# A change to a kernel

A Trainium2 kernel in raw Bass. Each change is traced through the code before it is run; then its result is given, and at the end why.

## The inputs

From the reference program:

~~~python
D_MODEL = 1024
BATCH = 1
SEQ = 128
DEPTH = 2
DEC_BATCH = 1
DEC_SEQ = 512
PAST_LEN = 128
GRID_W = 64
EPS = 1e-6
CONV_W = 512
CONV_K = 3
GLA_HEADS = 4
GLA_DK = 128
GLA_DV = 128
GLA_QK_W = GLA_HEADS * GLA_DK
GLA_W = GLA_HEADS * GLA_DV
GLA_RANK = 16
GLA_TAU = 16.0
GLA_CHUNK = 64
ATT_HEADS = 8
ATT_KV_HEADS = 2
ATT_GROUP = ATT_HEADS // ATT_KV_HEADS
HEAD_DIM = 64
ATT_W = ATT_HEADS * HEAD_DIM
KV_W = ATT_KV_HEADS * HEAD_DIM
WINDOW = 128
BLOCK = 128
ROPE_THETA = 10000.0
N_BRANCH = 3
BRANCH_W = 512
N_EXPERT_GROUPS = 4
EXPERTS_PER_GROUP = 4
N_EXPERTS = N_EXPERT_GROUPS * EXPERTS_PER_GROUP
TOP_K = 2
D_EXPERT = 256
SPLITS = (CONV_W, CONV_W, CONV_W, GLA_QK_W, GLA_QK_W, GLA_W, GLA_W, GLA_RANK, GLA_RANK, ATT_W, KV_W, KV_W, D_MODEL, D_MODEL, D_MODEL)
N_IN = sum(SPLITS)
NEG_INF = -1e30
kernel_name = "hybrid_diffusion_prefix_step"
_drawn_inputs = setup_inputs
def setup_inputs(seed: int = 0) -> dict:
    key = jax.random.key(seed)
    ks = jax.random.split(key, 27)
    D = D_MODEL
    def nrm(i, shape, scale):
        return jax.random.normal(ks[i], shape, jnp.float32) * scale
    return {
        "x_prompt": nrm(0, (BATCH, SEQ, D), 1.0),
        "x_sample": nrm(1, (DEC_BATCH, DEC_SEQ, D), 1.0),
        "state_gla": nrm(2, (DEC_BATCH, DEPTH, 2, GLA_HEADS, GLA_DK, GLA_DV), 0.5),
        "cache_k": nrm(3, (DEC_BATCH, DEPTH, PAST_LEN, ATT_KV_HEADS, HEAD_DIM), 1.0),
        "cache_v": nrm(4, (DEC_BATCH, DEPTH, PAST_LEN, ATT_KV_HEADS, HEAD_DIM), 1.0),
        "c": nrm(5, (DEC_BATCH, D), 1.0),
        "c_ctx": nrm(6, (D,), 1.0),
        "w_ada": nrm(7, (DEPTH, D, 6 * D), 0.5 * D ** -0.5),
        "b_ada": nrm(8, (DEPTH, 6 * D), 0.02),
        "norm1_g": 1.0 + nrm(9, (DEPTH, D), 0.02),
        "norm2_g": 1.0 + nrm(10, (DEPTH, D), 0.02),
        "w_in": nrm(11, (DEPTH, D, N_IN), D ** -0.5),
        "conv_w": nrm(12, (DEPTH, CONV_K, CONV_W), CONV_K ** -0.5),
        "gla_w_gate": nrm(13, (DEPTH, 2, GLA_RANK, GLA_QK_W), GLA_RANK ** -0.5),
        "gla_b_gate": 1.0 + nrm(14, (DEPTH, 2, GLA_QK_W), 0.5),
        "gla_norm_g": 1.0 + nrm(15, (DEPTH, GLA_W), 0.02),
        "attn_sink": nrm(16, (DEPTH, ATT_HEADS), 0.5),
        "w_branch": nrm(17, (DEPTH, N_BRANCH, BRANCH_W, D), BRANCH_W ** -0.5),
        "w_out": nrm(18, (DEPTH, D, D), D ** -0.5),
        "w_route_group": nrm(19, (DEPTH, D, N_EXPERT_GROUPS), D ** -0.5),
        "b_route_group": nrm(20, (DEPTH, N_EXPERT_GROUPS), 0.01),
        "w_route_expert": nrm(21, (DEPTH, D, N_EXPERTS), D ** -0.5),
        "b_route_expert": nrm(22, (DEPTH, N_EXPERTS), 0.01),
        "w_exp_gate": nrm(23, (DEPTH, N_EXPERTS, D, D_EXPERT), D ** -0.5),
        "w_exp_up": nrm(24, (DEPTH, N_EXPERTS, D, D_EXPERT), D ** -0.5),
        "w_exp_down": nrm(25, (DEPTH, N_EXPERTS, D_EXPERT, D), D_EXPERT ** -0.5),
        "final_norm_g": 1.0 + nrm(26, (D,), 0.02),
    }
def setup_inputs(seed=0):
    import zlib
    import numpy as np
    out = dict(_drawn_inputs(seed))
    spreads = {}
    factors = {'state_gla': 8.0,
     'cache_k': 3.459,
     'cache_v': 3.142,
     'norm2_g': 3.519,
     'gla_norm_g': 5.393,
     'attn_sink': 8.0,
     'b_route_group': 8.0,
     'b_route_expert': 8.0,
     'final_norm_g': 2.796}
    for name, (base, spread) in spreads.items():
        noise = np.random.default_rng([zlib.crc32(name.encode()), seed]).standard_normal(out[name].shape)
        drawn = base * np.exp(spread * noise) if base else spread * noise
        out[name] = jnp.asarray(drawn.astype(out[name].dtype))
    for name, factor in factors.items():
        out[name] = (out[name] * factor).astype(out[name].dtype)
    return out
~~~

## The kernel

This version passes the check below. Parts that the changes do not touch are left out, as marked.

~~~python
from contextlib import ExitStack
import numpy as np
import concourse.bass as bass
import concourse.mybir as mybir
F32 = mybir.dt.float32
F32R = mybir.dt.float32r
I32 = mybir.dt.int32
BF16 = mybir.dt.bfloat16
U32 = mybir.dt.uint32
ALU = mybir.AluOpType
ACT = mybir.ActivationFunctionType
AX = mybir.AxisListType
P = 128
DEPTH, D = 2, 1024
KC = D // P
SAMPLE, PROMPT = 512, 128
TOK = SAMPLE + PROMPT
TILES = TOK // P
# ... lines 19 to 36 left out
SET = 1
SPLITS = (CONV_W, CONV_W, CONV_W, HEADS * DK, HEADS * DK, HEADS * DV, HEADS * DV, RANK, RANK, AH * HD, KVH * HD, KVH * HD, D, D, D)
# ... lines 39 to 68 left out
def layer_items(l):
# ... lines 70 to 79 left out
    if l + 1 < DEPTH:
# ... lines 81 to 92 left out
ITEMS = [layer_items(l) for l in range(DEPTH)]
# ... lines 94 to 110 left out
for _name, _n in (("ident", P), ("rot", P), ("iota", P), ("strip", 4 * P), ("fwd", CHUNK),
# ... lines 112 to 119 left out
def shape_constants():
# ... lines 121 to 125 left out
    put("ident", np.eye(P))
# ... lines 127 to 147 left out
    put("tokid", np.stack([np.broadcast_to(r[:, None], (P, TILES)), np.broadcast_to(P * np.arange(TILES), (P, TILES))], -1).reshape(P, 2 * TILES))
# ... lines 149 to 160 left out
def build(nc, a, out_yp, out_ys, out_st, out_ck, out_cv):
    with ExitStack() as ctx:
        ctx.enter_context(nc.allow_non_contiguous_dma(reason="small vectors, one element per partition"))
        sems = []
        def sem(name):
            sems.append(ctx.enter_context(nc.semaphore(name)))
            return sems[-1]
# ... lines 168 to 171 left out
        def at(name, shape, dt, offset):
            return nc.alloc_sbuf_tensor_at(name, shape, dt, offset=offset)
# ... lines 174 to 179 left out
        ROW = 4 * TOK
        o_ht = room(2 * KC * ROW)
        o_yhi = room(12 * ROW)
        o_ylo = room(12 * ROW)
        o_w = room(2 * KC * ROW + 64)
# ... lines 185 to 200 left out
        info = own("info", [P, 2 * DEPTH + 2], I32)
# ... lines 202 to 205 left out
        ident, rot, iota, strip = (C(n) for n in ("ident", "rot", "iota", "strip"))
        tri_in = at("tri_in", [P, 2 * P], F32, o_ht)
        crow = at("crow", [2 * KC, P], F32, o_ht + 16 * P)
        eps = C("cst")[:, 0:1]
        one = C("cst")[:, 1:2]
        hT_hi = at("hT_hi", [P, KC, TOK], F32R, o_ht)
        hT_lo = at("hT_lo", [P, KC, TOK], F32R, o_ht + KC * ROW)
        yT_hi = at("yT_hi", [P, 12, TOK], F32R, o_yhi)
        yT_lo = at("yT_lo", [P, 12, TOK], F32R, o_ylo)
        zT_hi = at("zT_hi", [P, KC, TOK], F32R, o_w)
        zT_lo = at("zT_lo", [P, KC, TOK], F32R, o_w + KC * ROW)
        x = at("x", [P, TILES, D], F32, o_yhi)
        gt = at("gt", [P, 2, D], F32, o_yhi + 8 * ROW)
        raw_more = at("raw_more", [P, EXU - RAW, 1024], F32, o_ylo)
        modA = at("modA", [P, 2, D], F32, o_ylo)
        modB = at("modB", [P, 2, D], F32, o_ylo + 8192)
        hbuf = at("hbuf", [P, 2, D], F32, o_ylo + 16384)
        junk = at("junk", [P, D], F32, o_ylo + 24576)
        mrow = at("mrow", [P, 512], F32, o_m + 8192)
# ... lines 225 to 231 stand in the diff
        En = at("En", [P, 2, TOK], F32, o_w + 6 * ROW)
        asum = at("asum", [P, TILES, P], F32, o_w + 7 * ROW)
        osq = at("osq", [P, TILES, DV], F32, o_w + 6 * ROW)
        tv = at("tv", [P, TILES, P], F32, o_w + 8 * ROW)
        zb = at("zb", [P, 2, TOK], F32, o_w + 9 * ROW)
        sp_ = at("sp_", [P, 2, TOK], F32, o_w + 11 * ROW)
        E_ = at("E_", [P, 2, TOK], F32, o_w + 13 * ROW)
        upad = at("upad", [P, TOK + 4], F32, o_w + 15 * ROW)
        qs = at("qs", [P, TOK], F32, o_yhi + 7 * ROW)
        ks = at("ks", [P, TOK], F32, o_ylo + 7 * ROW)
        NST = SCH + 2
        st = [at("st0", [P, NST, DV], F32, o_yhi + 8 * ROW), at("st1", [P, NST, DV], F32, o_ylo + 8 * ROW)]
        attm = [at("attm0", [P, TILES, P], F32, o_yhi + 10 * ROW), at("attm1", [P, TILES, P], F32, o_ylo + 10 * ROW)]
        rgT = at("rgT", [P, TOK], F32, o_yhi + 11 * ROW)
        yb = at("yb", [P, TILES, DV], F32, o_ylo + 11 * ROW)
        tvT = at("tvT", [P, TOK], F32, o_ylo + 11 * ROW)
# ... lines 248 to 259 left out
        s_sb = at("s_sb", [P, 2, TILES, 4 * P], F32, o_w)
        tv_end = o_w + 9 * ROW
# ... lines 262 to 267 left out
        assert tv_end + KCOLS * 4 + 4096 + 4 * ROW <= o_w + 16 * ROW
        sg = at("sg", [P, 2, TOK], F32, o_m)
        zacc = at("zacc", [P, TOK], F32, o_m + 2 * ROW)
        zA = at("zA", [P, TOK], F32, o_m + 4 * ROW)
        h2T = at("h2T", [P, 2, KC, P], F32, o_ht)
        lgT = at("lgT", [P, TILES, P], F32, o_ht + 12288)
# ... lines 274 to 280 stand in the diff
        Hq = at("Hq", [P, TILES * NE, 8], BF16, o_ht + 21504)
        Lm = at("Lm", [P, TILES * NE, 16], BF16, o_ht + 22784)
        blk = at("blk", [P, NE, 16], F32, o_ht + 25344)
        vals = at("vals", [P, 1, 16], F32, o_ht + 26368)
        spr = at("spr", [P, 8, 16], F32, o_ht + 26432)
        slot_tab = at("slot_tab", [P, NE * 16 + P + NE], F32, o_m + 4 * ROW)
        block_m, spread_m, expert_m = slot_tab[:, 0:NE * 16], slot_tab[:, NE * 16:NE * 16 + P], slot_tab[:, NE * 16 + P:]
        xT_hi = at("xT_hi", [P, 2, KC, SLOTS], F32R, o_w)
        xT_lo = at("xT_lo", [P, 2, KC, SLOTS], F32R, o_w + 8192)
        hidT_hi = at("hidT_hi", [P, 2, 2, SLOTS], F32R, o_w + 16384)
        hidT_lo = at("hidT_lo", [P, 2, 2, SLOTS], F32R, o_w + 18432)
        hid = at("hid", [P, 2, FE], F32, o_w + 20480)
        hg = at("hg", [P, 2, FE], F32, o_w + 22528)
        yo = at("yo", [P, 2, D], F32, o_w + 24576)
# ... lines 295 to 340 left out
        ss, sd, rstd = small[:, 0:5], small[:, 5:10], small[:, 10:15]
# ... lines 342 to 344 left out
        ps = ctx.enter_context(nc.psum_tensor("ps", [P, 8, 512], F32))
        psf = ps[:, :, :].rearrange("p b c -> p (b c)")
        def pair(i, n=TOK, m=P):
            return psf[0:m, 1024 * i:1024 * i + n]
# ... lines 349 to 357 left out
        mod_d = nc.dram_tensor("mod_scratch", (2, ADA_BLOCKS, D), F32, kind="Internal").ap()
        x_d = nc.dram_tensor("x_scratch", (TOK, D), F32, kind="Internal").ap()
        h2_d = nc.dram_tensor("h2_scratch", (TOK, D), F32, kind="Internal").ap()
        zA_d = nc.dram_tensor("merge_scratch", (KC * P, TOK), F32, kind="Internal").ap()
        ye_d = nc.dram_tensor("expert_scratch", (ROUNDS * NE * SLOTS, D), F32, kind="Internal").ap()
        s_held = {e.engine: sem(f"held_{i}") for i, e in enumerate((nc.sync, nc.gpsimd, nc.scalar, nc.vector, nc.tensor))}
# ... lines 364 to 370 stand in the diff
        s_raw = [sem(f"raw_loaded{i}") for i in range(RAW)]
        s_rawx = [sem(f"raw_expert_loaded{i}") for i in range(EXU)]
        s_lay, s_lay2, s_lay3 = sem("layer_rows_loaded"), sem("layer_consts_loaded"), sem("rope_table_loaded")
# ... lines 374 to 377 left out
        s_sd, s_h, s_hps, s_hhi, s_hT = sem("norm_root"), sem("h_ready"), sem("h_transposed"), sem("hT_hi_ready"), sem("hT_ready")
# ... lines 379 to 407 left out
        s_yg = [gather_sem(f"token_rows_loaded{i}") for i in range(TILES)]
        r_first = sem("first_row_weighed")
        r_added = [sem(f"experts_added{i}") for i in range(TILES)]
        s_fy = sem("final_ready")
        s_fg, s_out, s_sto = sem("final_gain_loaded"), sem("outputs_stored"), sem("states_stored")
# ... lines 413 to 478 left out
        def rounds_before(eng, l):
# ... lines 480 to 482 left out
            return eng.value_load(info[0:1, ds(l * 2, 1)], min_val=1, max_val=5 * DEPTH)
# ... lines 484 to 497 left out
        def _(sp):
# ... lines 499 to 512 left out
            def load_ada(item):
                _, l, b, k = item
                j = SLOT[item]
                sp.dma_start(raw_slot(j), w_ada_u[ds(l * D + k * P, P), b * D:(b + 1) * D]).then_inc(raw_landed(j), 16)
# ... lines 517 to 522 left out
            def load_small(l):
# ... lines 524 to 530 left out
                sp.dma_start(sink[:, :], a["attn_sink"][ds(l, 1), :].broadcast_to([P, AH])).then_inc(s_lay2, 16)
# ... lines 532 to 535 left out
                sp.dma_start(b_rt[:, 0:NG], a["b_route_group"][ds(l, 1), :].broadcast_to([P, NG])).then_inc(s_lay2, 16)
                sp.dma_start(b_rt[:, NG:], a["b_route_expert"][ds(l, 1), :].broadcast_to([P, NE])).then_inc(s_lay2, 16)
# ... lines 538 to 567 left out
            for l in range(DEPTH):
                if l:
                    done = rounds_before(sp, l)
                for i, item in enumerate(ITEMS[l]):
# ... lines 572 to 574 left out
                        sp.wait_ge(r_lo, SET + (EXU if i < NEXT_V else RAW) + done * ROUND_UNITS - NEXT_V + i + 1)
                        hold(sp)
                    if l and i == 0:
# ... lines 578 to 584 stand in the diff
                        load_rows(item[1], item[2], raw_slot(SLOT[item]), raw_landed(SLOT[item]))
                    else:
                        load_unit(l, item[2])
# ... lines 588 to 593 left out
                    if l == 0 and 0 <= i - CLEAR_AT < CLEARS:
                        n = (ROUNDS - 1) * NE * SLOTS // CLEARS
                        sp.dma_start(ye_d[NE * SLOTS + (i - CLEAR_AT) * n:NE * SLOTS + (i - CLEAR_AT + 1) * n, :].rearrange("(b r) d -> b (r d)", r=8),
                                     a["zeros"].rearrange("(o r) n -> o (r n)", o=1).broadcast_to([n // 8, 8 * D])).then_inc(s_clear, 16)
                if l + 1 < DEPTH:
                    sp.wait_ge(s_sd, SET + (l + 1) * 2 * TILES)
                    load_rows(l + 1, 0, junk, s_rows)
                sp.wait_ge(s_info, SET + l + 1)
                done = rounds_before(sp, l)
                now = rounds_now(sp, l)
# ... lines 604 to 609 stand in the diff
                    sp.wait_ge(r_lo, SET + EXU + g)
                    hold(sp)
                    def load(turn, j, e, q):
# ... lines 613 to 631 left out
                    def epilogue():
                        for q in (4, 5):
                            load(NE // 2 - 1, 6 + q, NE - 1, q)
                        for j in range(NEXT_V):
                            sp.wait_ge(r_lo, SET + g + NE // 2 * EXU + RAW + j + 1)
                            if l + 1 < DEPTH:
                                for kk in range(2):
                                    sp.dma_start(raw[:, j, 512 * kk:512 * kk + 512].rearrange("p (k n) -> p k n", k=1),
                                                 w_in_u[:, ds((l + 1) * KC + 2 * j + kk, 1), C_GV:C_GV + 512]).then_inc(s_rawx[j], 16)
                            else:
# ... lines 642 to 650 stand in the diff
                sp.dma_start(dst, x[:, t, :]).then_inc(s_out, 16)
            sp.wait_ge(s_out, SET + 16 * (TILES + 2 * DEPTH))
            sp.wait_ge(s_sto, SET + 16 * 2 * HEADS * DEPTH)
        @block.gpsimd
        def _(pool):
# ... lines 656 to 671 left out
            for l in range(DEPTH):
# ... lines 673 to 703 left out
                for t in range(TILES):
                    for k in range(2):
                        hold(pool)
                        nc.gpsimd.indirect_dma_start(
                            out=yg[t][:, k, :], out_offset=None, in_=ye_d,
                            in_offset=bass.IndirectOffsetOnAxis(ap=pos[:, k, t:t + 1].bitcast(U32), axis=0)).then_inc(s_yg[t], 16)
        @block.scalar
        def _(act):
            set_semaphores(act, 2)
            A = nc.scalar.activation
            xs = a["x_sample"].rearrange("b (t p) d -> p (b t) d", p=P)
            act.wait_ge(s_c0, SET + 32)
            A(crow[:, :], crow[:, :], ACT.Silu).then_inc(s_cond, 1)
            act.wait_ge(s_const, SET + 32)
            def root(t, done_):
                act.drain()
                A(junk[:, :], x[:, t, :], ACT.Square, accum_out=ss[:, t:t + 1])
                act.drain()
                A(sd[:, t:t + 1], ss[:, t:t + 1], ACT.Sqrt, bias=eps, scale=1.0 / D).then_inc(done_, 1)
            def weigh_first(l, t):
                act.wait_ge(s_yg[t], 32 * l)
                A(yg[t][:, 0, :], yg[t][:, 0, :], ACT.Copy, scale=wt1[:, t, :]).then_inc(r_first, 1)
# ... lines 726 to 730 left out
            def load_mod(dst, b, loaded):
                for g in range(2):
                    act.dma_start(dst[:, g, :], mod_d[g:g + 1, b, :].broadcast_to([P, D])).then_inc(loaded, 16)
            act.drain()
            A(g_ln[:, 0:1], eps, ACT.Sqrt)
            for l in range(DEPTH):
                def first_root(t):
                    if l:
                        act.wait_ge(r_added[t], SET + l)
# ... lines 740 to 745 stand in the diff
                    if t >= 2:
                        act.wait_ge(s_hT, SET + l * TILES + t - 1)
                    act.wait_ge(s_hps, SET + l * 2 * TILES + t + 1)
                    g = 0 if t < PT else 1
                    for k in range(KC // 2):
                        A(hbuf[:, t % 2, k * P:(k + 1) * P], pair(2 + t % 2, 1024)[:, k * P:(k + 1) * P], ACT.Identity,
                          bias=modT[:, k // 4, k % 4, g:g + 1], scale=modT[:, 2 + k // 4, k % 4, g:g + 1])
# ... lines 753 to 759 left out
                if l:
                    weigh_first(l, 0)
# ... lines 762 to 770 stand in the diff
                    act.wait_ge(s_hb, SET + l * TILES + t + 1)
                    nc.scalar.copy(hT_hi[:, :, t * P:(t + 1) * P], hbuf[:, t % 2, :].rearrange("p (k n) -> p k n", k=KC)).then_inc(s_hhi, 1)
                    if t + ahead < TILES:
# ... lines 774 to 779 stand in the diff
                        for d in range(2):
                            act.dma_start(w_gate[2 * RANK * d:2 * RANK * d + RANK, :], a["gla_w_gate"].rearrange(
                                "l d r n -> (l d r) n")[ds(l * 2 * RANK + d * RANK, RANK), :]).then_inc(s_lay2, 16)
# ... lines 783 to 799 left out
                def gla_softplus(h):
                    hh = l * HEADS + h
                    for d in range(2):
                        act.wait_ge(s_gzb, SET + hh * 2 + d + 1)
                        A(sp_[:, d, :], zb[:, d, :], ACT.Abs)
                    act.drain()
                    for d in range(2):
                        A(sp_[:, d, :], sp_[:, d, :], ACT.Exp, scale=-1.0)
                    act.drain()
                    for d in range(2):
                        A(sp_[:, d, :], sp_[:, d, :], ACT.Ln, bias=one).then_inc(s_gsp, 1)
                def gla_exps(h):
                    hh = l * HEADS + h
                    for d in range(2):
                        act.wait_ge(s_gcb, SET + hh * 2 + d + 1)
                        A(E_[:, d, :], cb[:, d, :], ACT.Exp, scale=1.0 / TAU)
                        A(En[:, d, :], cb[:, d, :], ACT.Exp, scale=-1.0 / TAU).then_inc(s_gE, 1)
                def gla_q(h):
# ... lines 818 to 820 left out
                    A(in_two(qs[:, :]), two(3), ACT.Copy, scale=float(DK) ** -0.5).then_inc(s_gqk, 1)
# ... lines 822 to 826 left out
                def gla_r(h):
# ... lines 828 to 830 left out
                    A(in_two(rgT[:, :]), two(3), ACT.Silu).then_inc(s_r, 1)
# ... lines 832 to 845 left out
                for h in range(HEADS):
# ... lines 847 to 858 left out
                    A(osq[:, :, :], pair(2).rearrange("p (t n) -> p t n", n=DV), ACT.Square).then_inc(s_gsq, 1)
                    act.wait_ge(s_gss, SET + hh + 1)
                    A(g_ln, g_ss, ACT.Ln, bias=eps, scale=1.0 / DV)
                    act.drain()
                    A(g_rs, g_ln, ACT.Exp, scale=-0.5).then_inc(s_grs, 1)
# ... lines 864 to 898 left out
                def gate_a(n, banks=3):
# ... lines 900 to 904 left out
                    A(in_two(sgA[:, :]), two(banks), ACT.Sigmoid).then_inc(s_sigA, 1)
# ... lines 906 to 908 left out
                def exps(p, b):
# ... lines 910 to 912 left out
                    for i in range(KVH):
                        j, hd = KVH * b + i, HEAD_OF[KVH * p + i]
                        A(s_sb[:, i, b, lo_:hi_], s_sb[:, i, b, lo_:hi_], ACT.Exp, bias=a_nm[:, j:j + 1], accum_out=a_rs[:, j:j + 1])
                        ins = A(a_es[:, j:j + 1], a_nm[:, j:j + 1], ACT.Exp, bias=sink[:, hd:hd + 1])
# ... lines 917 to 941 left out
                for n in range(KC):
# ... lines 943 to 946 left out
                    for i, what in enumerate(("mB", "mC")):
# ... lines 948 to 956 left out
                        A(in_two(sg[:, i, :]), two(merge_pair(n, 2 * i)), ACT.Sigmoid).then_inc(s_sig, 1)
# ... lines 958 to 965 left out
                A(g_ln[:, 0:1], eps, ACT.Sqrt)
# ... lines 967 to 974 left out
                def copy_h2(t):
                    act.wait_ge(s_hps, SET + (l * 2 + 1) * TILES + t + 1)
# ... lines 977 to 999 left out
                A(gex[:, :, :], gex[:, :, :], ACT.Exp)
                A(e21[:, :, :], e21[:, :, :], ACT.Exp).then_inc(s_gxe, 1)
# ... lines 1002 to 1006 left out
                with act.Fori(0, now) as r:
# ... lines 1008 to 1015 left out
                    def silu(turn, e, used):
                        act.wait_ge(r_used, SET + EX_SPL + g * ROUND_UNITS + turn * EXU + used)
                        A(hg[:, e % 2, :], ps[:, 4 + e % 2, 0:FE], ACT.Silu).then_inc(r_hg, 1)
# ... lines 1019 to 1044 left out
                    def epilogue():
                        result(NE // 2 - 1, 0)
                        result(NE // 2 - 1, 1)
                        for j in range(NEXT_V):
                            if l + 1 < DEPTH:
# ... lines 1050 to 1052 left out
                        if l + 1 == DEPTH:
# ... lines 1054 to 1056 left out
                A(g_ln[:, 0:1], eps, ACT.Sqrt)
            for t in range(2):
                weigh_first(DEPTH, t)
            for t in range(TILES):
                act.wait_ge(r_added[t], SET + DEPTH)
                root(t, s_sd)
                if t + 2 < TILES:
                    weigh_first(DEPTH, t + 2)
        @block.vector
        def _(dve):
# ... lines 1067 to 1070 left out
            def norm_tile(l, t):
                if t >= 2:
                    dve.wait_ge(s_hps, SET + (l * 2 + 1) * TILES + t - 1)
                    dve.wait_ge(s_h2s[t % 2], SET + 16 * (l * tiles_of(t) + t // 2))
                V.scalar_tensor_tensor(hbuf[:, t % 2, :], x[:, t, :], rstd[:, t:t + 1], modA[:, gl(t), :], ALU.mult, ALU.mult)
                dve.drain()
                V.tensor_tensor(hbuf[:, t % 2, :], hbuf[:, t % 2, :], modB[:, gl(t), :], ALU.add).then_inc(s_h, 1)
            def sum_rows(l, t):
                dve.wait_ge(s_yg[t], 32 * l)
                dve.wait_ge(r_first, SET + (l - 1) * TILES + t + 1)
                V.scalar_tensor_tensor(yg[t][:, 0, :], yg[t][:, 1, :], wt2[:, t, :], yg[t][:, 0, :], ALU.mult, ALU.add)
                dve.drain()
            def gate_rows(l, t):
                if t == 0:
                    dve.wait_ge(s_gtl, SET + 64 * l)
                V.tensor_tensor(yg[t][:, 0, :], yg[t][:, 0, :], gt[:, gl(t), :], ALU.mult)
                dve.drain()
            def add_experts(l, t):
                V.tensor_tensor(x[:, t, :], x[:, t, :], yg[t][:, 0, :], ALU.add).then_inc(r_added[t], 1)
# ... lines 1090 to 1096 left out
            for l in range(DEPTH):
# ... lines 1098 to 1117 left out
                        dve.drain()
                        ins = V.scalar_tensor_tensor(mrow[r, :], mrow[r, :], 1.0, rows_[r, 512:], ALU.add, ALU.mult)
                    ins.then_inc(s_mrow, 1)
# ... lines 1121 to 1133 stand in the diff
                        ins = V.tensor_scalar(hbuf[:, t % 2, k * P:(k + 1) * P], pair(2 + t % 2, 1024)[:, k * P:(k + 1) * P],
                                              modT[:, 2 + k // 4, k % 4, gl(t):gl(t) + 1], modT[:, k // 4, k % 4, gl(t):gl(t) + 1], ALU.mult, ALU.add)
                    ins.then_inc(s_hb, 1)
                if l:
                    add_rows(l, 0)
                    sum_rows(l, 0)
                    gate_rows(l, 0)
                    add_experts(l, 0)
# ... lines 1142 to 1148 stand in the diff
                        modulate_half(t)
                        if t + 2 < TILES:
                            sum_rows(l, t + 2)
# ... lines 1152 to 1159 stand in the diff
                    for t in range(TILES):
                        modulate_half(t)
# ... lines 1162 to 1168 stand in the diff
                for d in range(2):
                    V.memset(attm[d][:, :, :], 0.0)
# ... lines 1171 to 1189 left out
                def decayed(h):
                    hh = l * HEADS + h
                    for d in range(2):
# ... lines 1193 to 1198 left out
                        ev = E_[:, d, :].rearrange("p (n c) -> p n c", c=CHUNK)[:, :, last:last + 1].broadcast_to([P, NCH, CHUNK])
                        V.tensor_tensor(sp_[:, d, :].rearrange("p (n c) -> p n c", c=CHUNK), En[:, d, :].rearrange("p (n c) -> p n c", c=CHUNK),
                                        ev, ALU.mult).then_inc(s_gin, 1)
                def masked_scores(h):
                    hh = l * HEADS + h
                    for d in range(2):
                        dve.wait_ge(s_gatt, SET + hh * 2 + d + 1)
                        for o in (0, CHUNK):
                            c = slice(o, o + CHUNK)
                            m = C(("fwd", "bwd")[d])[c, :].bitcast(I32).rearrange("p (o c) -> p o c", o=1).broadcast_to([CHUNK, TILES, CHUNK])
# ... lines 1209 to 1316 left out
                def normalise(p, b):
# ... lines 1318 to 1322 left out
                    V.reciprocal(a_rd[:, j], a_rd[:, j])
# ... lines 1324 to 1380 left out
                for hf in range(2):
                    for t in range(TILES):
# ... lines 1383 to 1394 left out
                        if hf:
                            dve.wait_ge(s_sd, SET + (l * 2 + 1) * TILES + t + 1)
                            V.reciprocal(rstd[:, t:t + 1], sd[:, t:t + 1])
# ... lines 1398 to 1405 left out
                def bc(ap, n):
                    return ap.broadcast_to([P, ap.shape[1], n])
# ... lines 1408 to 1410 left out
                def per_row(ap, rows_):
                    return ap.rearrange("p (o n) -> p o n", o=1).broadcast_to([P, rows_, ap.shape[1]])
# ... lines 1413 to 1448 left out
                for k, Ek in enumerate((E1, E2)):
                    V.tensor_tensor((rtmp, rpos)[k][:, :, :], C("base").rearrange("p (o e) -> p o e", o=1).broadcast_to([P, TILES, NE]), Ek[:, :, :], ALU.mult)
# ... lines 1451 to 1457 left out
                V.reciprocal(pgrp[:, :, :], gsum[:, :, :])
                V.reciprocal(wt2[:, :, :], wt1[:, :, :])
# ... lines 1460 to 1467 left out
                V.tensor_tensor(cge[:, :], cmax[:, :].broadcast_to([P, 4]), C("thr"), ALU.is_gt)
# ... lines 1469 to 1488 left out
                with dve.Fori(0, now) as r:
# ... lines 1490 to 1496 left out
                    def own_blocks():
# ... lines 1498 to 1502 left out
                        V.tensor_tensor(spr[:, :, :], vals[:, :, :].broadcast_to([P, 8, 16]), spread_m.rearrange("p (h n) -> p h n", h=8), ALU.mult).then_inc(r_oh, 1)
# ... lines 1504 to 1506 left out
                    for e in range(EARLY):
                        V.tensor_tensor(onehot[:, e, :, :], iota.rearrange("p (o s) -> p o s", o=1).broadcast_to([P, TILES, SLOTS]),
                                        rkm[:, :, e:e + 1].broadcast_to([P, TILES, SLOTS]), ALU.is_equal).then_inc(r_oh, 1)
# ... lines 1510 to 1517 left out
                    V.tensor_tensor(Hm[:, :, :], iota[:, 0:P:16].rearrange("p (o h) -> p o h", o=1).broadcast_to([P, TILES * NE, 8]),
                                    rhi[:, :, :].broadcast_to([P, TILES * NE, 8]), ALU.is_equal)
                    V.tensor_tensor(Lm[:, :, :], iota[:, 0:16].rearrange("p (o n) -> p o n", o=1).broadcast_to([P, TILES * NE, 16]),
                                    rlo[:, :, :].broadcast_to([P, TILES * NE, 16]), ALU.is_equal)
                    dve.drain()
                    V.tensor_scalar(Hp[:, :, :], Hm[:, :, :], C("tokid")[:, 0:1], None, ALU.mult)
                    V.tensor_tensor(Hq[:, :, :].rearrange("p (t e) h -> p t (e h)", t=TILES), Hm[:, :, :].rearrange("p (t e) h -> p t (e h)", t=TILES),
                                    C("tokid").rearrange("p (t i) -> p t i", i=2)[:, :, 1:2].broadcast_to([P, TILES, P]), ALU.mult).then_inc(r_oh, 1)
                    def positions():
                        V.tensor_scalar(rkm[:, :, :], rkm[:, :, :], -float(SLOTS), None, ALU.add)
                        V.tensor_tensor(rge[:, :, :], rsel[:, :, :].rearrange("p k (t o) -> p (k t) o", o=1).broadcast_to([P, 2 * TILES, 4]),
# ... lines 1529 to 1581 left out
                    def epilogue():
                        turned_hidden(NE // 2 - 1, 1)
                        for j in range(NEXT_V):
                            if l + 1 < DEPTH:
                                dve.wait_ge(r_hi, SET + g * ROUND_UNITS + NE // 2 * EXU + j + 1)
                                V.tensor_tensor(lo_of(ring_of(j)), raw_slot(j), hi_of(ring_of(j)).bitcast(F32), ALU.subtract).then_inc(r_lo, 1)
                        if l + 1 == DEPTH:
# ... lines 1589 to 1592 left out
            sum_rows(DEPTH, 0)
            gate_rows(DEPTH, 0)
            add_experts(DEPTH, 0)
            for t in range(TILES):
                more = t + 1 < TILES
                if more:
                    sum_rows(DEPTH, t + 1)
                dve.wait_ge(s_sd, SET + DEPTH * 2 * TILES + t + 1)
                V.reciprocal(rstd[:, t:t + 1], sd[:, t:t + 1])
                if more:
                    gate_rows(DEPTH, t + 1)
                dve.drain()
                if t == 0:
                    dve.wait_ge(s_fg, SET + 16)
                V.scalar_tensor_tensor(x[:, t, :], x[:, t, :], rstd[:, t:t + 1], fgain[:, :], ALU.mult, ALU.mult).then_inc(s_fy, 1)
                if more:
                    add_experts(DEPTH, t + 1)
        @block.tensor
        def _(pe):
            pe.sem_inc(r_used, EX_SPL)
            set_semaphores(pe, 4)
            mm = nc.tensor.matmul
            tr = nc.tensor.transpose
# ... lines 1616 to 1619 left out
            def feature(l, what, n, b, act_pair, nk=KC, m=P, chunk0=0, chunks=None):
# ... lines 1621 to 1623 left out
                for k in chunks or range(nk):
                    for i, (w, h) in enumerate(passes(ring)):
                        for c in range(2):
                            ins = mm(ps[0:m, 2 * b + c, 0:HT], w[:, k * m:(k + 1) * m], act_pair[h][:, chunk0 + k, HT * c:HT * (c + 1)],
# ... lines 1628 to 1630 left out
            def tokens(l, what, n, act_pair, bank, tile_done=None):
# ... lines 1632 to 1634 left out
                for kk in range(2):
                    k = 2 * j + kk
                    cols = slice(512 * kk, 512 * kk + 512)
                    for t in range(TILES):
                        for i, (w, h) in enumerate(passes(ring)):
                            ins = mm(ps[:, bank(t), :], act_pair[h][:, k, t * P:(t + 1) * P], w[:, cols],
# ... lines 1641 to 1644 left out
            def ada_quad(l, p, k):
# ... lines 1646 to 1650 left out
                for c in range(4):
                    rows_ = raw_slot(SLOT["ada", l, 2 * p + c // 2, k])[:, 512 * (c % 2):512 * (c % 2) + 512]
                    ins = mm(ps[32 * c:32 * c + 2, ada_bank(l, p), :], condT[:, k, :], rows_, start=(k == 0), stop=(k == KC - 1))
# ... lines 1654 to 1657 left out
            tr(ps[:, 1, 0:2 * KC], crow[:, :], ident[0:2 * KC, 0:2 * KC]).then_inc(s_cond, 1)
            pe.wait_ge(s_cond, SET + 3)
            pe.wait_ge(s_init, SET + 1)
            for l in range(DEPTH):
# ... lines 1662 to 1668 left out
                def mod_columns():
                    pe.wait_ge(s_mrow, SET + l * ADA_PAIRS + 1)
                    for j in range(4):
                        for c in range(4):
                            r = slice(32 * c, 32 * c + 2)
# ... lines 1674 to 1685 stand in the diff
                    if t == PT:
                        pe.wait_ge(s_v, SET + l * TILES + 1)
                    for j in units:
                        if t == 0 and l == 0:
                            pe.wait_ge(s_split, SET + j + 1)
                        for kk in range(2):
                            for q, (w, h) in enumerate(passes(ring_of(j))):
                                ins = mm(ps[:, t % PT, :], hT[h][:, 2 * j + kk, t * P:(t + 1) * P], w[:, 512 * kk:512 * kk + 512],
# ... lines 1694 to 1713 left out
                def gate_logits(h):
                    for c in range(2):
                        for d in range(2):
                            r = slice(2 * RANK * d, 2 * RANK * d + RANK)
                            ins = mm(ps[:, 2 * d + c, 0:HT], w_gate[r, h * DK:(h + 1) * DK], lrT[r, HT * c:HT * (c + 1)], start=True, stop=True)
                            if c:
                                ins.then_inc(s_gz, 1)
                def gla_scores(h):
                    hh = l * HEADS + h
                    for d in range(2):
# ... lines 1724 to 1728 left out
                        for t in range(TILES):
                            ins = tr(psf[:, 1024 * (2 + d) + t * P:1024 * (2 + d) + (t + 1) * P], sp_[:, d, t * P:(t + 1) * P], ident)
# ... lines 1731 to 1735 left out
                        for t in range(TILES):
                            cs = slice(t * P, (t + 1) * P)
                            ins = mm(psf[:, 1024 * d + t * P:1024 * d + (t + 1) * P], En[:, d, cs], cb[:, d, cs], start=True, stop=True)
                        ins.then_inc(s_gatt, 1)
                def gla_state_sums(h):
# ... lines 1741 to 1743 left out
                    for d in range(2):
                        def both(d_, t):
                            for q in range(2):
                                o = CHUNK * q
                                ins_ = mm(state_sum(d_, 2 * t + q), zb[o:o + CHUNK, d_, t * P:(t + 1) * P],
# ... lines 1749 to 1757 left out
                def gla_out(h):
# ... lines 1759 to 1761 left out
                    for t in range(TILES):
                        dst = ps[:, 4 + t // 4, (t % 4) * DV:(t % 4 + 1) * DV]
                        mm(dst, asum[:, t, :], v_sb[:, h, t, :], start=True, stop=False, skip_group_check=True)
                        for d in range(2):
                            for n in (2 * t, 2 * t + 1):
# ... lines 1767 to 1773 left out
                                ins = mm(dst[o:o + CHUNK, :], cb[:, d, n * CHUNK:(n + 1) * CHUNK], st[d][:, i, :], start=False, stop=(d == 1),
                                         skip_group_check=True)
                    ins.then_inc(s_go, 1)
                def gla_turn(h):
                    hh = l * HEADS + h
                    pe.wait_ge(s_gy, SET + hh + 1)
                    for t in range(TILES):
                        ins = tr(psf[:, t * P:(t + 1) * P], yb[:, t, :], ident)
# ... lines 1782 to 1792 left out
                for t in range(TILES):
                    ins = tr(psf[:, 3072 + t * P:3072 + (t + 1) * P], tvT[:, t * P:(t + 1) * P], ident)
# ... lines 1795 to 1823 left out
                def rotate(j):
# ... lines 1825 to 1831 left out
                    mm(ps[:, 0, :], rot, qraw[:, 0:SAMPLE], start=True, stop=True).then_inc(s_rot, 1)
# ... lines 1833 to 1840 left out
                def scores(p, b):
# ... lines 1842 to 1857 left out
                    for to, from_, m in parts:
                        for i in range(KVH):
                            rows = slice(HD * i, HD * (i + 1))
                            ins = mm(ps[:, score_bank(i, b), to:to + m], qT[rows, p % 2, b * P:(b + 1) * P], kT[rows, from_:from_ + m], start=True, stop=True)
                    ins.then_inc(s_sc, 1)
                def turn(p, b):
# ... lines 1864 to 1869 left out
                    for j in range(ktiles(b)):
                        for i in range(KVH):
                            ins = tr(ps[:, 2 + i, j * P:(j + 1) * P], s_sb[:, i, b, lo_ + j * P:lo_ + (j + 1) * P], ident)
                    ins.then_inc(s_pt, 1)
                def weigh(p, b):
# ... lines 1875 to 1882 left out
                    for j, v in enumerate(vals):
                        for i in range(KVH):
                            o = HD * i
                            dst = ps[o:o + HD, 4, 0:P] if b == PT else ps[o:o + HD, 5, b * P:(b + 1) * P]
                            ins = mm(dst, v[:, o:o + HD], pT[:, i, j * P:(j + 1) * P], start=(j == 0), stop=(j == len(vals) - 1))
# ... lines 1888 to 1890 left out
                tr(ps[:, 5, 0:P], ckd[:, :], ident)
                tr(ps[:, 5, P:2 * P], qraw[:, SAMPLE:], ident).then_inc(s_kt, 1)
# ... lines 1893 to 1948 left out
                def out_tile(t):
# ... lines 1950 to 1953 left out
                    for i in range(4):
# ... lines 1955 to 1958 left out
                        for kk in range(2):
                            for q, (w, h) in enumerate(passes(ring_of(u))):
                                ins = mm(ps[:, 5 + t % 2, :], zT[h][:, 2 * j + kk, t * P:(t + 1) * P], w[:, 512 * kk:512 * kk + 512],
# ... lines 1962 to 1966 left out
                def turn_h2(t):
# ... lines 1968 to 1972 left out
                    for k in range(KC):
                        ins = tr(psf[:, 1024 * (t % 2) + k * P:1024 * (t % 2) + (k + 1) * P], hbuf[:, t % 2, k * P:(k + 1) * P], ident)
                    ins.then_inc(s_hps, 1)
                def route(t):
# ... lines 1977 to 1979 left out
                    for k in range(KC):
                        c = k % 4
                        ins = mm(ps[32 * c:32 * c + 32, 4, 0:P], w_rt[:, k, :], h2T[:, t % 2, k, :], start=(k < 4), stop=(k >= 4))
                    ins.then_inc(s_lt, 1)
                def fold(t):
# ... lines 1985 to 1987 left out
                    mm(ps[:, 6, t * 32:t * 32 + NG + NE], lgT[:, t, :], C("fold"), start=True, stop=True).then_inc(s_rl, 1)
                for t in range(TILES):
# ... lines 1990 to 1992 left out
                    if t >= 3:
                        route(t - 3)
                        if l + 1 < DEPTH:
                            ada_quad(l + 1, 0, t - 3)
                def first_quads(k0, k1):
                    if l + 1 < DEPTH:
# ... lines 1999 to 2011 left out
                for t in range(TILES + 1):
                    for i in range(min(t + 1, TILES)):
                        ins = mm(ps[:, 6, t * NE:(t + 1) * NE], tri_b[:, 0:P] if i == t else tri_b[:, P:], Em[:, i, :], start=(i == 0), stop=(i == min(t, TILES - 1)))
# ... lines 2015 to 2020 left out
                with pe.Fori(0, now) as r:
# ... lines 2022 to 2035 left out
                    def spread_slots():
                        pe.wait_ge(r_oh, SET + g * 4 + 4)
                        mm(ps[:, 6, 256:256 + NE], spr[:, :, :].rearrange("p h n -> p (h n)"), expert_m, start=True, stop=True).then_inc(r_idx, 1)
# ... lines 2039 to 2103 left out
    ins = {n: nc.dram_tensor(f"in_{n}", v.shape, F32, kind="ExternalInput").ap() for n, v in arrays.items()}
# ... lines 2105 to 2108 left out
~~~

## The check

Each version is built for the chip and then run in the instruction-level simulator with its race detector on. The run must end, and the outputs must be finite and agree with the reference within bounds. A version can fail by a data race, a semaphore race, a deadlock, NaN or inf, wrong values, a read of memory that it has not written, or a refusal by the build. The simulator fills memory that was never written with NaN and refuses most reads of bytes that still belong to an earlier tile.

## Change 1, to the kernel above

~~~diff
--- before.py
+++ after.py
@@ -225,7 +225,6 @@
         w_more = at("w_more", [P, 2, 1024], F32R, o_m)
         w_v3 = at("w_v3", [P, 2, 1024], F32R, o_w + 32768)
         w_lr = at("w_lr", [P, 2, KC * LRW], F32R, o_w + 21504)
-        diag = at("diag", [P, 2, P], F32, o_w + 20480)
         otmp = at("otmp", [P, 2, 512], F32, o_ht + 8192)
         v_sb = at("v_sb", [P, HEADS, TILES, DV], F32, o_w)
         cb = at("cb", [P, 2, TOK], F32, o_w + 4 * ROW)
@@ -274,7 +273,8 @@
         xg = at("xg", [P, 2, D], F32, o_ht + 8192)
         yg = [raw[:, 4:6, :], at("yg1", [P, 2, D], F32, o_ylo), at("yg2", [P, 2, D], F32, o_ylo + 8192),
               at("yg3", [P, 2, D], F32, o_w + 12288), at("yg4", [P, 2, D], F32, o_w + 24576)]
-        fgain = at("fgain", [P, D], F32, o_ylo + 16384)
+        x_scaled = lambda l, t: yg[t][:, 1, :] if l else yg[3 + t % 2][:, t // 2 % 2, :]
+        fgain = at("fgain", [P, D], F32, o_ht + 28672)
         onehot = at("onehot", [P, EARLY, TILES, SLOTS], BF16, o_ht + 16384)
         Hm = at("Hm", [P, TILES * NE, 8], BF16, o_ht + 18944)
         Hp = at("Hp", [P, TILES * NE, 8], BF16, o_ht + 20224)
@@ -364,7 +364,7 @@
         s_x0, s_c0 = [sem(f"x_loaded_first{i}") for i in range(2)], sem("cond_loaded")
         s_rows = sem("next_mod_rows_loaded")
         s_mT, s_clear = sem("mod_columns_projected_copied"), sem("later_rounds_cleared")
-        s_dg, s_hb = sem("rstd_diagonal_ready"), sem("h_half_modulated")
+        s_dg, s_xr, s_hb = sem("rstd_ready"), sem("x_scaled"), sem("h_half_modulated")
         s_vt = sem("v_tile_projected")
         s_out_tile = sem("projected_tile")
         s_const, s_init, s_cond = sem("consts_loaded"), sem("init_done"), sem("cond_ready")
@@ -578,7 +578,7 @@
                         for t in range(TILES):
                             sp.wait_ge(s_yg[t], 32 * l)
                     if l and i == NEXT_V:
-                        sp.wait_ge(r_added[0], SET + l)
+                        sp.wait_ge(s_hps, SET + l * 2 * TILES + 1)
                     if item[0] == "ada":
                         load_ada(item)
                     elif item[0] == "rows":
@@ -604,6 +604,8 @@
                 for i in range(2):
                     sp.wait_ge(s_h2s[i], SET + 16 * tiles_of(i) * (l + 1))
                 sp.wait_ge(s_hps, SET + (l + 1) * 2 * TILES)
+                if l + 1 == DEPTH:
+                    sp.dma_start(fgain[:, :], a["final_norm_g"].rearrange("(o d) -> o d", o=1).broadcast_to([P, D])).then_inc(s_fg, 16)
                 hold(sp)
                 with sp.Fori(0, now) as r:
                     g = (done + r) * ROUND_UNITS
@@ -642,9 +644,6 @@
                                 hold(sp)
                                 sp.sem_inc(s_rawx[j], 32)
                     expert_steps(sp, prologue, step, epilogue)
-            for t in range(TILES):
-                sp.wait_ge(s_yg[t], 32 * DEPTH)
-            sp.dma_start(fgain[:, :], a["final_norm_g"].rearrange("(o d) -> o d", o=1).broadcast_to([P, D])).then_inc(s_fg, 16)
             for t in range(TILES):
                 sp.wait_ge(s_fy, SET + t + 1)
                 dst = out_ys[0, t * P:(t + 1) * P, :] if t < PT else out_yp[0]
@@ -740,6 +739,11 @@
                     else:
                         act.wait_ge(s_x0[int(t >= 2)], SET + (48 if t >= 2 else 32))
                     root(t, s_sd)
+                def scale_rows(t):
+                    act.wait_ge(s_dg, SET + l * TILES + t + 1)
+                    if l == 0 and t >= 4:
+                        act.wait_ge(s_hps, SET + t - 3)
+                    A(x_scaled(l, t), x[:, t, :], ACT.Copy, scale=rstd[:, t:t + 1]).then_inc(s_xr, 1)
                 def modulate_half(t):
                     if t == 0:
                         act.wait_ge(s_mT, SET + 2 * l + 2)
@@ -762,9 +766,12 @@
                     weigh_first(l, 1)
                 first_root(0)
                 if l:
+                    scale_rows(0)
                     weigh_first(l, 2)
                 else:
                     first_root(1)
+                    scale_rows(0)
+                    scale_rows(1)
                 ahead = 1 if l else 2
                 for t in range(TILES):
                     modulate_half(t)
@@ -774,6 +781,8 @@
                         first_root(t + ahead)
                     if l and t + 3 < TILES:
                         weigh_first(l, t + 3)
+                    if t + ahead < TILES:
+                        scale_rows(t + ahead)
                     if t == PT:
                         if l:
                             act.dma_start(x_d.rearrange("(t p) d -> p t d", p=P), x[:, :, :]).then_inc(s_xsav, 16)
@@ -1121,13 +1130,9 @@
                 def mod_columns():
                     dve.wait_ge(s_mT, SET + 2 * l + 1)
                     V.tensor_copy(modT[:, :, :, :], ps[:, 0:4, 0:8].rearrange("p c (j g) -> p c j g", j=4)).then_inc(s_mT, 1)
-                def rstd_diagonal(t):
+                def first_rstd(t):
                     dve.wait_ge(s_sd, SET + l * 2 * TILES + t + 1)
-                    V.reciprocal(rstd[:, t:t + 1], sd[:, t:t + 1])
-                    dve.drain()
-                    if t >= 2:
-                        dve.wait_ge(s_hps, SET + l * 2 * TILES + t - 1)
-                    V.tensor_scalar(diag[:, t % 2, :], ident, rstd[:, t:t + 1], None, ALU.mult).then_inc(s_dg, 1)
+                    V.reciprocal(rstd[:, t:t + 1], sd[:, t:t + 1]).then_inc(s_dg, 1)
                 def modulate_half(t):
                     dve.wait_ge(s_hps, SET + l * 2 * TILES + t + 1)
                     for k in range(KC // 2, KC):
@@ -1142,7 +1147,7 @@
                     mod_columns()
                     sum_rows(l, 1)
                     for t in range(TILES):
-                        rstd_diagonal(t)
+                        first_rstd(t)
                         if t + 1 < TILES:
                             gate_rows(l, t + 1)
                             add_experts(l, t + 1)
@@ -1152,8 +1157,8 @@
                         dve.drain()
                         hT_low(t)
                 else:
-                    rstd_diagonal(0)
-                    rstd_diagonal(1)
+                    first_rstd(0)
+                    first_rstd(1)
                     add_rows(l, 0)
                     mod_columns()
                     dve.drain()
@@ -1162,7 +1167,7 @@
                         dve.drain()
                         hT_low(t)
                         if t + 2 < TILES:
-                            rstd_diagonal(t + 2)
+                            first_rstd(t + 2)
                 dve.drain()
                 if l:
                     dve.wait_ge(s_xsav, SET + 16 * l)
@@ -1674,12 +1679,11 @@
                             ins = mm(ps[:, c, 2 * j:2 * j + 2], mrow[r, j * P:(j + 1) * P], ident[r, 32 * c:32 * c + 2], start=True, stop=True)
                     ins.then_inc(s_mT, 1)
                 def turn_x(t):
-                    pe.wait_ge(s_dg, SET + l * TILES + t + 1)
+                    pe.wait_ge(s_xr, SET + l * TILES + t + 1)
                     if t >= 2:
                         pe.wait_ge(s_hT, SET + l * TILES + t - 1)
                     for k in range(KC):
-                        ins = mm(psf[:, 1024 * (2 + t % 2) + k * P:1024 * (2 + t % 2) + (k + 1) * P], x[:, t, k * P:(k + 1) * P], diag[:, t % 2, :],
-                                 start=True, stop=True)
+                        ins = tr(psf[:, 1024 * (2 + t % 2) + k * P:1024 * (2 + t % 2) + (k + 1) * P], x_scaled(l, t)[:, k * P:(k + 1) * P], ident)
                     ins.then_inc(s_hps, 1)
                 def v_tile(t, units=range(4)):
                     pe.wait_ge(s_hT, SET + l * TILES + t + 1)
~~~

### Trace

**Step 1. The hunks.**
- Buffers: `diag` (o_w+20480) goes.
- Buffers: `x_scaled` aliases `yg`; `fgain` moves from o_ylo+16384 to o_ht+28672.
- Semaphores: `s_xr` is new; `s_dg` now means rstd ready.
- SP: the wait at `i == NEXT_V` becomes `s_hps >= SET + l*2*TILES + 1`.
- SP: the `fgain` load moves ahead of the last layer's rounds; the final `s_yg` waits go.
- ACT: `scale_rows` is added, before the loop and inside it.
- DVE: `first_rstd` loses a drain, an `s_hps` wait and the diagonal.
- PE: `turn_x` waits on `s_xr` and transposes `x_scaled` with `ident`.

**Step 2. Addresses.** ROW = 2560. `yg3` is o_w+12288..20480 and `yg4` is o_w+24576..32768. `w_v3` starts at 32768, `w_lr` at 21504, and `v_sb` takes 0..10240. Since `w_lr` is [2, KC*LRW], LRW up to 48 ends by 24576; LRW is not printed, but layer 1 already holds `yg4` live beside the same `w_lr`. `yg1` and `yg2` are o_ylo+0..16384, below `hbuf` at 16384. `cb` (10240..15360), `En` (15360..20480), `zb` (23040..28160) and `sp_` (28160..33280) do overlap the new data, so step 6 takes them up.

**Step 3. Layer 0 slots.** t=0: yg3 slot 0. t=1: yg4 slot 0. t=2: yg3 slot 1. t=3: yg4 slot 1. t=4: yg3 slot 0 again. Could t=4 overwrite a slot PE still reads? `if l == 0 and t >= 4: act.wait_ge(s_hps, SET + t - 3)` waits for SET+1, which is `turn_x(0)` complete. That is the right count.

**Step 4. Layer 1 slots.** `yg[t][:, 1, :]` was read by `sum_rows(1, t)`. Is ACT's overwrite ordered after it? DVE does sum_rows, a drain, gate_rows, `add_experts` (`r_added[t]`), then ACT's root raises `s_sd`, then `first_rstd(t)` raises `s_dg`, which `scale_rows(t)` awaits. The gather into the slot was awaited by ACT itself in `weigh_first`. Ordered.

For t=0 the slot is raw[:,5,:]. SP's loads from item NEXT_V on could refill it. The new wait is SET+11 at l=1: ten increments from layer 0 (five turn_x, five turn_h2) plus `turn_x(0)`. The read is complete. That count also implies `r_added[0]` through root, s_dg and s_xr, so the old protection of slot 0 remains.

**Step 5. Can that SP wait close a cycle?** `turn_x(0)` at l=1 needs DVE's `mod_columns`, hence `s_mrow` for pair 0. Its quads run in layer 0 (`ada_quad(l + 1, 0, t - 3)` and `first_quads` under `l + 1 < DEPTH`), and its rows are loaded into `junk` before the rounds. The first four v units sit in slots refilled by the epilogue. None of it visibly needs items from NEXT_V on; PE's order in the left-out lines is not printed.

**Step 6. Later writers over x_scaled.** `cb`, `En`, `zb`, `sp_` follow gate logits (`s_gz`), which PE issues after projecting every tile. The Trainium skill's TensorE page states that MATMULs start and complete in program order, so those increments cover turn_x(4). `yT_lo`, `modA` and `modB` over yg1/yg2 come after projections or the merge; the lines that load the mods are left out. `attm1` is memset early at o_ylo+25600, outside both.

**Step 7. ACT/DVE/PE by hand, layer 1.** ACT: weigh 0, weigh 1, root 0, scale 0. DVE: add_experts(0), mod_columns, sum_rows(1) (weigh 1 is done), first_rstd(0), so s_dg reaches SET+6 and scale 0 proceeds. ACT weighs 2. PE turns 0; DVE has gated and added tile 1, modulates 0, sums tile 2, then does hT_low(0). ACT at t=0: modulate, copy, root 1, weigh 3, scale 1. DVE at t=1 issues first_rstd(1), needing root 1, which precedes scale 1. At t=1: root 2 needs r_added[2], given by DVE before modulate 1; weigh 4; scale 2 needs DVE's t=2, whose path through sum_rows(3) needs only weigh 3. At t=3: root 4, scale 4; t=4 adds nothing. No cycle.

**Step 8. Layer 0.** Root 0, root 1, scale 0, scale 1; DVE gives both first_rstd before mod_columns. At t=0, root 2 precedes scale 2, and DVE's first_rstd(2) follows hT_low(0), which needs the `s_hhi` already raised. At t=2, scale 4 needs s_dg SET+5 and s_hps SET+1. Both arrive.

**Step 9. Removed drain and wait.** Who used the drain besides the diagonal? `gate_rows(t+1)` reads what sum_rows wrote, and sum_rows ends in its own drain. modT is followed by sum_rows' drain (l=1) or the explicit drain (l=0). hbuf reuse has a drain before each `hT_low`. The removed `s_hps` wait guarded only diag; `modulate_half` waits for its own tile.

**Step 10. rstd and x lifetime.** The second norm rewrites rstd after a later `s_sd`, and `root` begins with `act.drain()`, so scale_rows has read it. x is overlaid by `yT_hi`; ACT's read reaches those writers through s_xr, PE and later projections.

**Step 11. Operands.** ACT Copy with a [P,1] scale, SBUF to SBUF, has the form `weigh_first` uses. The transpose is F32 128x128 into F32 PSUM, the same form as `turn_h2`. Eight outputs fill two banks, pair 2+t%2, as before. The result is (x·rstd) transposed, equal to x.T @ diag(rstd).

**Step 12. fgain.** o_ht+28672..32768 lies within the 40960-byte region, clear of `spr`, which ends at 26944. hT_lo formerly held these bytes; `s_hps >= SET + 20` puts the load after PE's last hT read and, through s_hT, DVE's writes. `xg` ends at 16384. Whether routing temporaries in the left-out declarations reach 28672 cannot be read. `s_fg` still gets one increment of 16, and DVE waits for it. Output stores wait on `s_fy`, so the dropped `s_yg` waits protected only the old place.

**Step 13. Weighing.** One extra semaphore is added; the total is not printed. No fault is met in the visible lines. The riskiest access is x_scaled(1, 0) in raw slot 5, closed by the new `s_hps` wait; next is fgain's new place, which depends on unseen declarations. A pass is expected, with a data race around fgain as the leading alternative.

Verdict before the run: it passes the check (chance of passing: 80 in 100).

### Result

The version passed the check.

## Why change 1 passed

A near version failed with a data race:

~~~text
RaceCondition: Single-core race (core 0)
WRITE(raw_49) without proper synchronization with prior op READ(raw_49) which is PE instruction #5276, but this WRITE is only synchronized with PE instructions through #5259. The current op is SDMA packets on HWDGE queue of SP (qSPDynamicHW) engines 0,1,2,3,4,5,6,7,8,9,10,11,12,13,14,15 (#392 on engine 0).
Prior Instruction I-14028 :  PE Matmult wait:S[x_scaled]>=7 out=[dt.float32@ps_set+2048:[[4096, 128], [1, 128]]] in=[dt.float32@con_52_set:[[1080, 128], [1, 128]], dt.float32@raw_49_set+5120:[[6144, 128], [1, 128]]] start_tensor_calc=True stop_tensor_calc=True is_transpose=True tile_size=(128, 128) tile_position=(0, 0) 
[cut]
~~~

From that version to this one:

~~~diff
--- before.py
+++ after.py
@@ -275,5 +275,5 @@
               at("yg3", [P, 2, D], F32, o_w + 12288), at("yg4", [P, 2, D], F32, o_w + 24576)]
         x_scaled = lambda l, t: yg[t][:, 1, :] if l else yg[3 + t % 2][:, t // 2 % 2, :]
-        fgain = at("fgain", [P, D], F32, o_ylo + 24576)
+        fgain = at("fgain", [P, D], F32, o_ht + 28672)
         onehot = at("onehot", [P, EARLY, TILES, SLOTS], BF16, o_ht + 16384)
         Hm = at("Hm", [P, TILES * NE, 8], BF16, o_ht + 18944)
@@ -579,5 +579,5 @@
                             sp.wait_ge(s_yg[t], 32 * l)
                     if l and i == NEXT_V:
-                        sp.wait_ge(r_added[0], SET + l)
+                        sp.wait_ge(s_hps, SET + l * 2 * TILES + 1)
                     if item[0] == "ada":
                         load_ada(item)
~~~

In layer 1, `x_scaled(1, 0)` is `yg[0][:, 1, :]`. Since `yg[0]` is `raw[:, 4:6, :]`, that is raw slot 5, which SP refills with later weights. ACT writes the scaled row there, then `turn_x(0)` reads it.

The near version held SP at `i == NEXT_V` with `sp.wait_ge(r_added[0], SET + l)`. DVE raises that semaphore before ACT's root, `first_rstd(0)`, `scale_rows(0)` and the PE read, so it orders none of them before the load.

The message names this pair: an SP-queue write to `raw_49` against PE's transpose, with `in=...raw_49_set+5120`. With rows of 6144 elements, 5120 = 5 × 1024 is the start of slot 5. The wait `S[x_scaled]>=7` is SET + TILES + 1 = 1 + 5 + 1, so this is `turn_x(0)` of layer 1.

The passing version waits for `s_hps` at SET + 11 = 12. Layer 0 supplies ten increments, and the eleventh rides on the last transpose of `turn_x(0)`. It also implies ACT's write, through `s_xr`. The deciding rule is from the code and the message: a wait covers only what precedes its increment. The near version's effect on a chip is not run; an early load would likely corrupt the transposed row.

The trace in hindsight. The forecast was right. Step 4 decided it: it placed t=0 in raw slot 5, counted the new wait as SET+11 and tied it to the end of `turn_x(0)`. Step 13 named the same access as the riskiest. Step 5 on slot refills and PE's order, step 6 on the projections preceding the later writers, and step 12 on the routing temporaries rested on left-out lines. The passing run shows no deadlock and no reported conflict there in the simulator.

To carry over. When a change stores a new intermediate in a buffer that a DMA later refills, move the refill's wait from the old last reader to the new one, and count the increments up to that reader's own completion.
